# A change to a kernel

A Trainium2 kernel in raw Bass. Each change is traced through the code before it is run; then its result is given, and at the end why.

## The inputs

From the reference program:

~~~python
D_MODEL = 1024
BATCH = 1
SEQ = 256
DEPTH = 2
DEC_BATCH = 1
DEC_SEQ = 256
PAST_LEN = 128
GRID_W = 64
Q_BLOCK = 128
ROPE_THETA = 10000.0
EPS = 1e-6
N_HEADS_A = 8
N_KV_HEADS_A = 2
HEAD_DIM_A = 64
N_HEADS_B = 8
QK_NOPE_DIM = 64
QK_ROPE_DIM = 32
V_DIM_B = 64
Q_LORA = 256
KV_LORA = 128
WIDTH_A = N_HEADS_A * HEAD_DIM_A
WIDTH_B = N_HEADS_B * V_DIM_B
D_MIX = WIDTH_A + WIDTH_B
KV_WIDTH_A = N_KV_HEADS_A * HEAD_DIM_A
D_IN = WIDTH_A + 2 * KV_WIDTH_A + Q_LORA + KV_LORA + QK_ROPE_DIM
D_FF = 2816
CONV_W = 3
N_MOD = 6
kernel_name = "hybrid_gqa_mla_convffn_encoder"
_drawn_inputs = setup_inputs
def setup_inputs(seed: int = 0) -> dict:
    key = jax.random.key(seed)
    ks = jax.random.split(key, 24)
    f32 = jnp.float32
    def nrm(k, shape, scale):
        return jax.random.normal(k, shape, f32) * scale
    def gain(k, shape):
        return 1.0 + 0.02 * jax.random.normal(k, shape, f32)
    return {
        "x_prompt": nrm(ks[0], (BATCH, SEQ, D_MODEL), 1.0),
        "x_sample": nrm(ks[1], (DEC_BATCH, DEC_SEQ, D_MODEL), 1.0),
        "c_prompt": nrm(ks[2], (BATCH, D_MODEL), 1.0),
        "c_sample": nrm(ks[3], (DEC_BATCH, D_MODEL), 1.0),
        "w_ada": nrm(ks[4], (DEPTH, D_MODEL, N_MOD * D_MODEL), 0.02),
        "b_ada": nrm(ks[5], (DEPTH, N_MOD * D_MODEL), 0.01),
        "g_attn": gain(ks[6], (DEPTH, D_MODEL)),
        "w_in": nrm(ks[7], (DEPTH, D_MODEL, D_IN), D_MODEL ** -0.5),
        "g_q_a": gain(ks[8], (DEPTH, HEAD_DIM_A)),
        "g_k_a": gain(ks[9], (DEPTH, HEAD_DIM_A)),
        "g_cq": gain(ks[10], (DEPTH, Q_LORA)),
        "w_uq": nrm(ks[11], (DEPTH, Q_LORA, N_HEADS_B * (QK_NOPE_DIM + QK_ROPE_DIM)), Q_LORA ** -0.5),
        "g_ckv": gain(ks[12], (DEPTH, KV_LORA)),
        "w_ukv": nrm(ks[13], (DEPTH, KV_LORA, N_HEADS_B * (QK_NOPE_DIM + V_DIM_B)), KV_LORA ** -0.5),
        "g_out_a": gain(ks[14], (DEPTH, WIDTH_A)),
        "g_out_b": gain(ks[15], (DEPTH, WIDTH_B)),
        "w_o": nrm(ks[16], (DEPTH, D_MIX, D_MODEL), D_MIX ** -0.5),
        "g_ffn": gain(ks[17], (DEPTH, D_MODEL)),
        "w_up": nrm(ks[18], (DEPTH, D_MODEL, 2 * D_FF), D_MODEL ** -0.5),
        "conv_w": nrm(ks[19], (DEPTH, CONV_W, 2 * D_FF), CONV_W ** -0.5),
        "conv_b": nrm(ks[20], (DEPTH, 2 * D_FF), 0.01),
        "w_down": nrm(ks[21], (DEPTH, D_FF, D_MODEL), D_FF ** -0.5),
        "g_final": gain(ks[22], (D_MODEL,)),
    }
def setup_inputs(seed=0):
    import zlib
    import numpy as np
    out = dict(_drawn_inputs(seed))
    spreads = {}
    factors = {'g_attn': 8.0,
     'g_q_a': 8.0,
     'g_k_a': 8.0,
     'g_cq': 8.0,
     'g_ckv': 6.842,
     'g_out_a': 7.082,
     'g_out_b': 7.209,
     'g_ffn': 5.532,
     'conv_b': 8.0,
     'g_final': 2.821}
    for name, (base, spread) in spreads.items():
        noise = np.random.default_rng([zlib.crc32(name.encode()), seed]).standard_normal(out[name].shape)
        drawn = base * np.exp(spread * noise) if base else spread * noise
        out[name] = __import__('jax').numpy.asarray(drawn.astype(out[name].dtype))
    for name, factor in factors.items():
        out[name] = (out[name] * factor).astype(out[name].dtype)
    return out
~~~

## The kernel

This version passes the check below. Parts that the changes do not touch are left out, as marked.

~~~python
from contextlib import ExitStack
import concourse.bass as bass
import numpy as np
from concourse import mybir
F32 = mybir.dt.float32
F32R = mybir.dt.float32r
ALU = mybir.AluOpType
ACT = mybir.ActivationFunctionType
AX_X = mybir.AxisListType.X
P = 128
D_MODEL = 1024
DEPTH = 2
SEQ = 256
NSEQ = 2
T = NSEQ * SEQ
TT = T // P
KD = D_MODEL // P
# ... lines 18 to 21 left out
HD = 64
# ... lines 23 to 25 left out
QK_B = NOPE + ROT
Q_LORA = 256
KV_LORA = 128
D_FF = 2816
FT = D_FF // P
N_MOD = 6
# ... lines 32 to 39 left out
SLOT = 1024
RING = 4
# ... lines 42 to 53 left out
SLOTS = _at
ROUNDS = SLOTS // RING
# ... lines 56 to 59 left out
PC_GCQ = PC_GOUT + KD
PC_GCKV = PC_GCQ + 2
PC_BADA = PC_GCKV + 1
PC_CW = PC_BADA + N_MOD * KD
PC_CB = PC_CW + 3 * 2 * FT
NPC = PC_CB + 2 * FT
SHIFT_A, SCALE_A, GATE_A, SHIFT_F, SCALE_F, GATE_F = range(N_MOD)
UNITS = [("a", s, p + 4 * g, g == 0) for s in range(NSEQ) for p in range(4) for g in range(2)]
# ... lines 68 to 87 stand in the diff
NORM_A_AT = 24
# ... lines 89 to 96 stand in the diff
    take("rstd1", 6)
    for c in range(len(CHUNKS)):
        for t in range(TT):
            take(("proj", c, t), t)
    for j in range(3):
        take(("lat", j), 4 + j)
    for s in range(4):
        for t in range(TT):
            take(("uq", s, t), t)
# ... lines 106 to 112 stand in the diff
        if i + 1 < NU and UNITS[i + 1][3]:
            take(("qt", i + 1), 4 + pairs % 2)
            pairs += 1
        if 0 <= i < NU:
            take(("s", i), i % 3)
        if 0 <= i - LAG_P < NU:
            take(("pt", i - LAG_P), 3)
        if 0 <= i - LAG_O < NU:
# ... lines 121 to 151 stand in the diff
        def sem(name):
            return ctx.enter_context(nc.semaphore(name))
        def put(name, shape, dt=F32, at=None):
            size = 4 * int(np.prod(shape[1:]))
            if at is None:
                at = base[0]
                base[0] += (size + 31) // 32 * 32
            return nc.alloc_sbuf_tensor_at(name, shape, dt, offset=at)
# ... lines 160 to 163 left out
        at_act = base[0]
        a_hi = put("a_hi", [P, 8, T], F32R)
        a_lo = put("a_lo", [P, 8, T], F32R)
        w_raw = put("w_raw", [P, RING, SLOT])
# ... lines 168 to 174 stand in the diff
        o_sb = put("o_sb", [P, TT, D_MODEL])
        rstd_diag = put("rstd_diag", [P, TT, P])
# ... lines 177 to 183 stand in the diff
        gfin = put("gfin", [P, KD])
        tab = put("tab", [P, 2, 2 * (HD + ROT)])
        ident = put("ident", [P, P])
        ones = put("ones", [P, P])
# ... lines 188 to 194 stand in the diff
        st_qk = put("st_qk", [P, 2, 40])
        st_o = put("st_o", [P, 2, 8])
# ... lines 197 to 206 left out
        ct_hi = put("ct_hi", [P, 3, T], F32R, at=at_act)
        ct_lo = put("ct_lo", [P, 3, T], F32R, at=at_act + 6144)
        prob = put("prob", [P, 3, 2, SEQ], at=at_act + 2048)
        prob_t = put("prob_t", [P, 2, 2, SEQ], at=at_act + 16384)
# ... lines 211 to 218 stand in the diff
        sq_qk = put("sq_qk", [P, TT, 4 * HD], at=at_o)
        rope_tmp = put("rope_tmp", [P, TT, 4 * HD], at=at_o + 4096)
        junk = put("junk", [P, 512], at=at_o + 14336)
        u_sb = put("u_sb", [P, 2, 2, T], at=at_proj)
        sil = put("sil", [P, 2, T], at=at_proj + 8192)
        af = put("af", [P, 2, T], at=at_proj + 12288)
        ps = ctx.enter_context(nc.psum_tensor("ps", [P, 8, 512], F32))
# ... lines 226 to 231 left out
        c_landed = sem("c_landed")
        shift0_landed = [sem(f"shift0_landed{k}") for k in range(2)]
        row_ready = sem("row_ready")
        loaded = sem("loaded")
        raw_landed = [sem(f"raw_landed{j}") for j in range(RING)]
        raw_free = sem("raw_free")
        hi_done = sem("hi_done")
        split_done = sem("split_done")
# ... lines 240 to 248 stand in the diff
        ssum_ready = sem("ssum_ready")
        diag_ready = sem("diag_ready")
# ... lines 251 to 286 left out
        def n_use(L, key):
            return USE[L][key][1]
        def wait_full(eng, L, key, plus=0):
            eng.wait_ge(full[bank(key)], n_use(L, key) + 1 + plus)
        def wait_free(eng, L, key, plus=0):
            n = n_use(L, key) + plus
            if type(n) is not int or n > 0:
                eng.wait_ge(free[bank(key)], n)
        def rot_view(ap, f):
# ... lines 296 to 301 stand in the diff
                sp.wait_ge(ada_used, 8 * n_vec + kt + 1)
                sp.dma_start(ada_raw[:, kt % 4, :], ada_slots[8 * n_vec + kt]).then_inc(ada_landed[kt % 4], 16)
            def load_round(L, r):
                for j in range(RING):
# ... lines 306 to 316 stand in the diff
                sp.dma_start(x[:, 4 * half:4 * half + 4, :], x_t[:, 4 * half:4 * half + 4, :]).then_inc(loaded, 16)
            sp.dma_start(par[:], params).then_inc(loaded, 16)
            sp.dma_start(gqk[:], g_qk).then_inc(loaded, 16)
            sp.dma_start(gfin[:], g_fin).then_inc(loaded, 16)
            sp.dma_start(tab[:], tables).then_inc(loaded, 16)
            sp.dma_start(ident[:], ident_d).then_inc(loaded, 16)
# ... lines 323 to 329 left out
            for k in range(KD):
                sp.wait_ge(y_done, k + 1)
                sp.dma_start(y_t[:, k, :], x[:, k, :]).then_inc(stored, 16)
            sp.wait_ge(stored, 16 * KD)
        @block.gpsimd
        def _(pool):
# ... lines 336 to 351 left out
            for L in range(DEPTH):
# ... lines 353 to 357 left out
                pool.wait_ge(free[bank(wait_b)], n_use(L, wait_b) + 1)
# ... lines 359 to 364 left out
                for t in range(TT):
                    nc.gpsimd.tensor_tensor(qb[:, t, :, NOPE:], qb[:, t, :, NOPE:],
                                            cos_b[:, t % 2:t % 2 + 1, :].broadcast_to([P, HEADS, ROT]), ALU.mult)
                    nc.gpsimd.tensor_copy(kb[:, t, :, NOPE:], kr_rot[:, t:t + 1, :].broadcast_to([P, HEADS, ROT]))
                nc.gpsimd.drain()
# ... lines 370 to 386 stand in the diff
        def _(pe):
            mm = nc.tensor.matmul
            pe.sem_inc(slot_free, RING - 1)
            def slot(L, s):
                pe.wait_ge(split_done, L * SLOTS + s + 1)
                return s % RING
            def product(out, stat, mov, first, last, release=0):
                hh = mm(out, stat[0], mov[0], start=first, stop=False)
                hl = mm(out, stat[0], mov[1], start=False, stop=False)
                if release >= 1:
                    hh.then_inc(slot_free, 1)
# ... lines 398 to 417 stand in the diff
            def norm_sums(L, half):
                n = 2 * L + half
                last_norm = L == DEPTH
                next_key = None if last_norm else [("proj", 0, 0), ("up", 0, 0, 0)][half]
                used = USES[6] if last_norm else n_use(L, f"norm{half + 1}")
                pe.wait_ge(ssum_ready, n + 1)
                if used > 0:
                    pe.wait_ge(free[6], used)
                for t in range(TT):
                    last = mm(ps[:, 6, t:t + 1], ssum[:, t * P:t * P + P], ones[:, 0:1], start=True, stop=True)
                last.then_inc(full[6], 1)
# ... lines 429 to 431 left out
                pe.wait_ge(free[6], used + 1)
# ... lines 433 to 435 left out
                last.then_inc(full[6], 1)
# ... lines 437 to 454 left out
            def down_tile(L, g, m, ks, release):
                key = ("down", g, m)
                n = GROUPS[g]
                j = slot(L, S_DOWN[g] + m)
                if 0 in ks:
                    wait_free(pe, L, key)
                for k in ks:
                    if m == 0:
                        pe.wait_ge(a_ready, L * FT + sum(GROUPS[:g]) + k + 1)
                    last = product(ps[:, bank(key), :], [r[:, j, k * P:k * P + P] for r in (w_hi, w_lo)],
                                   [r[:, k, :] for r in (a_hi, a_lo)], k == 0, k == n - 1, release * int(k == ks[0]))
                if n - 1 in ks:
                    last.then_inc(full[bank(key)], 1)
            pe.wait_ge(const_ready, 1)
            pe.wait_ge(c_ready, 1)
            for k in range(KD):
                if k % 4 == 0:
                    pe.wait_ge(shift0_landed[k // 4], 16)
                for b in range(2):
                    last = mm(ps[0:NSEQ, b, :], cact[:, k, :], shift0[:, k, b * 512:(b + 1) * 512], start=(k == 0),
                              stop=(k == KD - 1))
                    if k == KD - 1:
                        last.then_inc(full[b], 1)
            pe.wait_ge(loaded, 16 * N_LOADS)
            pe.wait_ge(row_ready, 1)
            for j in range(KD):
# ... lines 481 to 487 stand in the diff
                    if c == len(CHUNKS) - 1:
                        pe.wait_ge(lat_ready, L + 1)
                        for j in range(3):
# ... lines 491 to 493 left out
                            last.then_inc(full[4 + j], 1)
                    halves = [0, 0]
                    def part(k, t, first, last, release=0):
                        j = halves[k // 4]
                        w = [r[:, j, (k % 4) * width:(k % 4 + 1) * width] for r in (w_hi, w_lo)]
                        st = [r[:, k, t * P:t * P + P] for r in (h_hi, h_lo)]
# ... lines 500 to 511 left out
                    else:
                        for t in range(TT):
# ... lines 514 to 518 left out
                            last.then_inc(full[t], 1)
                width = 2 * QK_B
                for s in range(4):
# ... lines 522 to 524 left out
                    for t in range(TT):
# ... lines 526 to 530 left out
                        last.then_inc(full[t], 1)
                pe.wait_ge(ct_ready, 3 * L + 3)
                for s in range(2):
                    j = slot(L, S_UKV + s)
                    for t in range(TT):
# ... lines 536 to 542 stand in the diff
                    last = nc.tensor.transpose(ps[:, 7, t * P:t * P + P], proj[:, t, C_K:C_K + P], ident[:])
                last.then_inc(full[7], 1)
                for i in range(-1, NU + LAG_O):
                    if i + 1 < NU and UNITS[i + 1][3]:
                        group, s, h, _ = UNITS[i + 1]
# ... lines 548 to 559 left out
                        last.then_inc(full[b], 1)
# ... lines 561 to 563 left out
                    if 0 <= i < NU:
                        group, s, h, _ = UNITS[i]
# ... lines 566 to 570 left out
                        for q in range(2):
                            if group == "a":
                                o = 64 * (h // 4)
                                st, mv = qk_t[o:o + 64, buf, q * P:q * P + P], ka_t[o:o + 64, s * SEQ:(s + 1) * SEQ]
                            else:
                                st, mv = qk_t[0:QK_B, buf, q * P:q * P + P], qk_t[0:QK_B, buf, SEQ:2 * SEQ]
                            last = mm(ps[:, i % 3, q * SEQ:(q + 1) * SEQ], st, mv, start=True, stop=True)
                        last.then_inc(full[i % 3], 1)
                    if 0 <= i - LAG_P < NU:
# ... lines 580 to 587 left out
                        last.then_inc(full[3], 1)
                    if 0 <= i - LAG_O < NU:
                        u = i - LAG_O
                        group, s, h, _ = UNITS[u]
# ... lines 592 to 602 left out
                        last.then_inc(full[b], 1)
# ... lines 604 to 606 left out
                    output_transposes(L, k)
                for m in range(2):
# ... lines 609 to 620 stand in the diff
                    if g == 0:
                        peeled = 1
                        for k in range(KD):
                            pe.wait_ge(h_ready, 16 * L + 8 + k + 1)
                            for j in range(2):
                                key = ("up", 0, 0, j)
                                if k == 0:
                                    slot(L, S_UP[0] + j)
                                    wait_free(pe, L, key)
# ... lines 630 to 632 left out
                                if k == KD - 1:
                                    last.then_inc(full[bank(key)], 1)
                        for j in range(2, RING):
                            key = ("up", 0, 1, j - 2)
                            slot(L, S_UP[0] + j)
                            wait_free(pe, L, key)
# ... lines 639 to 641 left out
                            last.then_inc(full[bank(key)], 1)
                    with pe.Fori(peeled, n // 2) as it:
                        for e in range(2):
                            for half in range(2):
                                key = ("up", g, e, half)
                                pe.wait_ge(split_done, 4 * it + (L * SLOTS + S_UP[g] + 2 * e + half + 1))
                                wait_free(pe, L, key, it)
                                j = (S_UP[g] + 2 * e + half) % RING
                                for k in range(KD):
                                    last = product(ps[:, bank(key), :],
# ... lines 652 to 665 stand in the diff
        def _(act):
            A = nc.scalar.activation
# ... lines 668 to 672 left out
            def root_of_norm(n_full, n):
                act.wait_ge(full[6], n_full)
                A(root[:], ps[:, 6, 0:TT], ACT.Sqrt, bias=eps[:], scale=1.0 / D_MODEL)
                nc.scalar.drain()
                act.sem_inc(free[6], 1)
                act.sem_inc(root_ready, 1)
            def make_h(L, half):
                sh, sc = (SHIFT_A, SCALE_A) if half == 0 else (SHIFT_F, SCALE_F)
                act.wait_ge(mod_ready, max(ADA_NUMBER[(L, sc)], ADA_NUMBER.get((L, sh), 0)) + 2)
                for k in range(KD):
                    n = 16 * L + 8 * half + k
                    act.wait_ge(xn_ready, n + 1)
                    if n >= 2:
# ... lines 686 to 693 stand in the diff
                A(sq_x[:, n % 2, :], x[:, k, :], ACT.Square).then_inc(sq_ready, 1)
# ... lines 695 to 702 left out
            def stats(g, s):
                for t in (2 * s, 2 * s + 1):
                    A(junk_o[:], o_sb[:, t, 512 * g:512 * g + 512], ACT.Square, scale=512 ** -0.5,
                      accum_out=st_o[:, 0, 2 * t + g:2 * t + g + 1])
                    nc.scalar.drain()
            def group_root(g):
                A(st_o[:, 1, g::2], st_o[:, 0, g::2], ACT.Sqrt, bias=eps[:]).then_inc(o_root, 1)
            def output_hi(L, k):
# ... lines 711 to 718 stand in the diff
                if k >= 2:
                    act.wait_ge(sq_q, k - 1)
                square_x(k, k)
            for b in range(2):
                act.wait_ge(full[b], 1)
# ... lines 724 to 726 left out
            for b in range(2):
                act.sem_inc(free[b], 1)
            for s in range(3):
                split_hi(0, s)
            for L in range(DEPTH):
# ... lines 732 to 734 left out
                for c, (col, width) in enumerate(CHUNKS):
                    for t in range(TT):
                        wait_full(act, L, ("proj", c, t))
                        nc.scalar.copy(proj[:, t, col:col + width], ps[:, t, 0:width]).then_inc(free[t], 1)
                    if c == 1:
                        nc.scalar.drain()
                        for t in range(TT):
                            A(junk[:, 0:Q_LORA], proj[:, t, C_CQ:C_CQ + Q_LORA], ACT.Square, scale=Q_LORA ** -0.5,
                              accum_out=st_lat[:, 0, t:t + 1])
                            nc.scalar.drain()
                            A(junk[:, 0:KV_LORA], proj[:, t, C_CKV:C_CKV + KV_LORA], ACT.Square,
                              scale=KV_LORA ** -0.5, accum_out=st_lat[:, 0, 4 + t:5 + t])
                            nc.scalar.drain()
                        A(st_lat[:, 1, :], st_lat[:, 0, :], ACT.Sqrt, bias=eps[:]).then_inc(lat_sq, 1)
                    if c >= 2:
# ... lines 750 to 755 left out
                        A(qk_stat(1, h0, nh), qk_stat(0, h0, nh), ACT.Sqrt, bias=eps[:],
                          scale=1.0 / HD).then_inc(qk_root, 1)
                    if c == len(CHUNKS) - 2:
                        for j in range(3):
                            wait_full(act, L, ("lat", j))
                            A(ct_hi[:, j, :], ps[:, 4 + j, :], ACT.Identity,
                              scale=par[:, L, PC_GCQ + j:PC_GCQ + j + 1]).then_inc(ct_hi_ready, 1)
# ... lines 763 to 789 left out
                for i in range(-1, NU):
# ... lines 791 to 804 left out
                    if i >= 0:
# ... lines 806 to 809 left out
                        for q in range(2):
                            A(prob[:, i % 3, q, :], ps[:, i % 3, q * SEQ:(q + 1) * SEQ], ACT.Exp,
                              bias=nmx[:, i, q:q + 1], scale=d ** -0.5, accum_out=sme[:, i, q:q + 1])
# ... lines 813 to 815 left out
                        if i in STATS_AT_UNIT:
                            g, s = STATS_AT_UNIT[i]
                            key = ("o", 16 * g + 8 * s + 7)
# ... lines 819 to 842 left out
                for g, n in enumerate(GROUPS):
                    first = sum(GROUPS[:g])
                    with act.Fori(0, n // 2) as it:
                        for e in range(2):
                            tile = L * FT + first + e
                            for half in range(2):
                                ft = 2 * it + (half * FT + first + e)
                                key = ("up", g, e, half)
                                act.wait_ge(full[bank(key)], it + (n_use(L, key) + 1))
                                A(u_sb[:, e, half, :], ps[:, bank(key), :], ACT.Identity,
                                  bias=par[:, L, bass.ds(ft + PC_CB, 1)],
                                  scale=par[:, L, bass.ds(ft + (PC_CW + 2 * FT), 1)]).then_inc(mid_tap, 1)
                            act.wait_ge(taps_done, 2 * it + (tile + 1))
                            A(sil[:, e, :], u_sb[:, e, 1, :], ACT.Silu).then_inc(sil_ready, 1)
                            act.wait_ge(af_ready, 2 * it + (tile + 1))
                            nc.scalar.copy(a_hi[:, bass.ds(2 * it + e, 1), :], af[:, e:e + 1, :]).then_inc(a_hi_ready, 1)
# ... lines 859 to 876 left out
            root_of_norm(USES[6] + 1, 2 * DEPTH)
# ... lines 878 to 925 stand in the diff
                V.reciprocal(rstd[:], root[:])
                V.drain()
                for t in range(TT):
                    V.tensor_scalar(rstd_diag[:, t, :], ident[:], rstd[:, t:t + 1], None, ALU.mult)
                V.drain()
                dve.sem_inc(diag_ready, 1)
            def normalise(L, half):
                root_diagonals(2 * L + half)
                wait_full(dve, L, f"rstd{half + 1}")
# ... lines 935 to 939 left out
                for k in range(KD):
                    V.tensor_tensor(xn[:, k % 2, :], x[:, k, :], ps[:, 6, :], ALU.mult).then_inc(xn_ready, 1)
                    if k == KD - 1:
                        V.drain()
                        dve.sem_inc(free[6], 1)
# ... lines 945 to 956 left out
            def output_lo(L, k):
# ... lines 958 to 962 left out
                dve.sem_inc(free[k % 4], 1)
# ... lines 964 to 969 left out
            def update_x(L, key, k, v, plus=0, done=True):
                wait_full(dve, L, key, plus)
# ... lines 972 to 980 stand in the diff
                dve.sem_inc(free[bank(key)], 1)
# ... lines 982 to 999 stand in the diff
                    g = gqk[:, L, w:w + 1, :]
                    V.tensor_tensor(cg[:, w], cos_a, g.broadcast_to([P, 2, HD]), ALU.mult)
# ... lines 1002 to 1026 left out
                for n, (w, h0, nh) in enumerate(QK_BLOCKS, len(QK_BLOCKS) * L):
# ... lines 1028 to 1057 left out
                    if n % len(QK_BLOCKS) == 1:
                        for j in range(3):
                            dve.wait_ge(ct_hi_ready, 3 * L + j + 1)
                            V.scalar_tensor_tensor(out=ct_lo[:, j, :], in0=ps[:, 4 + j, :],
                                                   scalar=par[:, L, PC_GCQ + j:PC_GCQ + j + 1],
                                                   in1=ct_hi[:, j, :].bitcast(F32), op0=ALU.mult, op1=ALU.subtract)
                            V.drain()
                            dve.sem_inc(free[4 + j], 1)
# ... lines 1066 to 1073 stand in the diff
                        wait_full(dve, L, ("s", i))
                        V.tensor_reduce(out=mx[:, i, :], in_=ps[:, i % 3, :].rearrange("p (q k) -> p q k", q=2),
                                        op=ALU.max, axis=AX_X)
                        V.drain()
                        V.tensor_scalar(nmx[:, i, :], mx[:, i, :], -d ** -0.5, None, ALU.mult).then_inc(max_ready, 1)
                    if 0 <= i - LAG_P < NU:
# ... lines 1080 to 1086 left out
                        dve.sem_inc(free[3], 1)
                        dve.sem_inc(pt_ready, 1)
                    if 0 <= i - LAG_O < NU:
                        u = i - LAG_O
                        group, s, h, _ = UNITS[u]
# ... lines 1092 to 1094 left out
                        V.tensor_tensor(o_sb[:, 2 * s:2 * s + 2, col:col + HD],
                                        ps[:, b, 0:2 * HD].rearrange("p (q d) -> p q d", q=2),
                                        rin[:, u, :].rearrange("p (q o) -> p q o", o=1).broadcast_to([P, 2, HD]),
                                        ALU.mult).then_inc(free[b], 1)
# ... lines 1099 to 1102 left out
                for k in range(LAG_O - 1, KD // 2 - 1):
                    output_lo(L, k)
# ... lines 1105 to 1111 stand in the diff
                for m in range(KD):
                    update_x(L, ("wo", m), m, GATE_A)
                    if m >= 1:
                        add_square(n_sq + m - 1)
# ... lines 1116 to 1122 stand in the diff
                    def tile(i, quad):
                        e = i % 2
                        at = 4 * quad + (first + i)
                        for half in range(2):
                            key = ("up", g, i, half)
                            b = bank(key)
                            dve.wait_ge(mid_tap, 8 * quad + (2 * (L * FT + first + i) + half + 1))
# ... lines 1130 to 1137 left out
                            dve.sem_inc(free[b], 1)
# ... lines 1139 to 1144 left out
                        lo_at = bass.ds(4 * quad + i, 1)
                        V.tensor_tensor(a_lo[:, lo_at, :], af[:, e:e + 1, :], a_hi[:, lo_at, :].bitcast(F32),
                                        ALU.subtract).then_inc(a_ready, 1)
# ... lines 1148 to 1154 stand in the diff
                    n_sq = 2 * KD + 2 * KD * L
                    for m in range(KD):
                        update_x(L, ("down", g, m), m, GATE_F, done=g == len(GROUPS) - 1)
# ... lines 1158 to 1164 stand in the diff
            dve.wait_ge(full[6], USES[6] + 2)
# ... lines 1166 to 1172 stand in the diff
def QT_BUF(u):
    return _block_of(u) % 2
# ... lines 1175 to 1194 left out
def _pack(inp):
    f = {k: np.asarray(v) for k, v in inp.items()}
    xs = np.concatenate([f["x_prompt"].reshape(SEQ, D_MODEL), f["x_sample"].reshape(SEQ, D_MODEL)], 0)
# ... lines 1198 to 1206 stand in the diff
    order = []
    base_cq = wa + 2 * kva
    order += list(range(base_cq, base_cq + Q_LORA + KV_LORA + ROT))
# ... lines 1210 to 1226 left out
    up = by_column_tile(f["w_up"], KD)
# ... lines 1228 to 1235 left out
    par = [_columns(f["g_attn"], KD), _columns(f["g_ffn"], KD),
           _columns(f["g_out_a"], KD // 2), _columns(f["g_out_b"], KD // 2),
           _columns(f["g_cq"], 2), _columns(f["g_ckv"], 1), _columns(f["b_ada"], N_MOD * KD),
# ... lines 1239 to 1245 stand in the diff
    return {k: np.ascontiguousarray(v) for k, v in ins.items()}
def kernel(**inputs):
# ... lines 1248 to 1252 left out
    y = nc.dram_tensor("y_t", (P, KD, T), F32, kind="ExternalOutput").ap()
# ... lines 1254 to 1257 left out
~~~

## The check

Each version is built for the chip and then run in the instruction-level simulator with its race detector on. The run must end, and the outputs must be finite and agree with the reference within bounds. A version can fail by a data race, a semaphore race, a deadlock, NaN or inf, wrong values, a read of memory that it has not written, or a refusal by the build. The simulator fills memory that was never written with NaN and refuses most reads of bytes that still belong to an earlier tile.

## Change 1, to the kernel above

~~~diff
--- before.py
+++ after.py
@@ -68,20 +68,17 @@
 UNITS += [("b", s, h, True) for s in range(NSEQ) for h in range(HEADS)]
 NU = len(UNITS)
 QK_BLOCKS = [(0, 0, 4), (0, 4, 4), (1, 8, 2)]
-STAGES = ["in", "attn", "wo", "up0", "down0", "up1", "down1", "up2"]
-def stage_vectors(L):
-    out = {"attn": (L, SCALE_F), "up0": (L, GATE_F)}
-    if L == 0:
-        out.update({"in": (L, GATE_A), "attn": (L, SHIFT_F), "wo": (L, SCALE_F)})
-    if L + 1 < DEPTH:
-        out.update({"down0": (L + 1, SHIFT_A), "up1": (L + 1, SCALE_A), "down1": (L + 1, GATE_A), "up2": (L + 1, SHIFT_F)})
-    return out
-ORDER = [(0, SCALE_A)] + [stage_vectors(L)[st] for L in range(DEPTH) for st in STAGES if st in stage_vectors(L)]
+ADA_FIRST = (0, SCALE_A)
+ADA_STAGES = {0: {"in": [(0, GATE_A)], "attn": [(0, SHIFT_F)], "wo": [(0, SCALE_F)], "up0": [(0, GATE_F)],
+                  "down0": [(1, SHIFT_A)], "up1": [(1, SCALE_A)], "down1": [(1, GATE_A)], "up2": [(1, SHIFT_F)],
+                  "down2": [(1, SCALE_F)]},
+              1: {"up0": [(1, GATE_F)]}}
+ORDER = [ADA_FIRST] + [v for L in range(DEPTH) for vs in ADA_STAGES[L].values() for v in vs]
 ADA_NUMBER = {v: n for n, v in enumerate(ORDER)}
-ADA_AT_UP = [{0: (0, 1), 1: (2, 3), 2: (4,), 3: (5,), 4: (6,), 5: (7,)}] * 2 + [{0: (0, 1), 1: (2, 3), 2: (4, 5), 3: (6, 7)}]
-ADA_AT_DOWN = [(), (0, 1), (2, 3), (4,), (5, 6), (7,), (), ()]
+ADA_AT_UP = [{i: (i,) for i in range(8)}, {i: (i,) for i in range(8)},
+             {0: (0, 1), 1: (2, 3), 2: (4,), 3: (5,), 4: (6,), 5: (7,)}]
+ADA_AT_DOWN = [(0, 1), (2,), (3,), (4,), (5,), (6,), (7,), ()]
 LAG_P, LAG_O = 2, 3
-ADA_VECTOR_E = 3
 NORM_WARM = (8, 14)
 WARM_UP = {-1: 14, 0: 12, 1: 8, 2: 6}
 STATS_AT_UNIT = {12: (0, 0), 20: (0, 1), 28: (1, 0)}
@@ -89,8 +86,6 @@
 def plan_banks(L, count):
     use = {}
     def take(key, bank):
-        if key[0] == "mod" and key[1] not in stage_vectors(L):
-            return
         use[key] = (bank, count[bank])
         count[bank] += 1
     take("norm1", 6)
@@ -106,7 +101,6 @@
     for s in range(2):
         for t in range(TT):
             take(("ukv", s, t), t)
-    take(("mod", "in"), 7)
     take("kat", 7)
     pairs = 0
     for i in range(-1, NU + LAG_O):
@@ -121,31 +115,25 @@
             take(("o", i - LAG_O), 6 + (i - LAG_O) % 2)
     for k in range(KD):
         take(("ot", k), k % 4)
-    take(("mod", "attn"), 7)
     for m in range(KD):
         take(("wo", m), 4 + m % 2)
-    take(("mod", "wo"), 7)
     take("norm2", 6)
     take("rstd2", 6)
     for g, n in enumerate(GROUPS):
         for i in range(n):
             take(("up", g, i, 0), 2 * (i % 2))
             take(("up", g, i, 1), 2 * (i % 2) + 1)
-        take(("mod", f"up{g}"), 7)
         for m in range(KD):
             take(("down", g, m), 4 + m % 2)
-        take(("mod", f"down{g}"), 7)
     return use
-USES = [1, 1, 0, 0, 0, 0, 0, 2]
+USES = [1, 1, 0, 0, 0, 0, 0, 1]
 USE = [plan_banks(L, USES) for L in range(DEPTH)]
 def ada_rounds(L):
-    out = {3: 4, 4: 4, 7: 4, 8: 4}
     if L == 0:
-        out.update({1: 4, 2: 4, 5: 4, 6: 4})
-    if L + 1 < DEPTH:
-        out.update({10: 4, 11: 4, 13: 4, 14: 2, 15: 2, 16: 4, 17: 4, 19: 4, 20: 4})
-    return out
-def encoder_kernel(nc, x_t, c_t, w_slots, ada_slots, params, g_qk, g_fin, tables, ident_d, y_t):
+        return {1: 4, 2: 4, 3: 4, 4: 4, 5: 4, 6: 4, 7: 3, 8: 3, 9: 2, 10: 4, 11: 4, 12: 2, 13: 2, 14: 2, 15: 2,
+                16: 4, 17: 4, 18: 2, 19: 3, 20: 3, 21: 4, 22: 4}
+    return {7: 3, 8: 3, 9: 2}
+def encoder_kernel(nc, x_t, c_t, c_rows, w_slots, shift_slots, ada_slots, params, g_qk, g_fin, tables, ident_d, y_t):
     ctx = ExitStack()
     with ctx:
         base = [16512]
@@ -168,7 +156,8 @@
         w_hi = put("w_hi", [P, RING, SLOT], F32R)
         w_lo = put("w_lo", [P, RING, SLOT], F32R)
         ada_raw = put("ada_raw", [P, 4, SLOT])
-        ada_acc = put("ada_acc", [P, NSEQ, SLOT])
+        c_all = put("c_all", [P, NSEQ, SLOT])
+        ada_prod = put("ada_prod", [P, SLOT])
         at_proj = base[0]
         proj = put("proj", [P, TT, D_IN])
         at_o = base[0]
@@ -177,7 +166,7 @@
         rstd = put("rstd", [P, TT])
         root = put("root", [P, TT])
         ssum = put("ssum", [P, T])
-        mod = put("mod", [P, N_MOD, KD, NSEQ])
+        mod = put("mod", [P, DEPTH, N_MOD, KD, NSEQ])
         cact = put("cact", [P, KD, NSEQ])
         par = put("par", [P, DEPTH, NPC])
         gqk = put("gqk", [P, DEPTH, 2, HD])
@@ -188,7 +177,6 @@
         eps = put("eps", [P, 1])
         kr_tmp = put("kr_tmp", [P, TT, ROT])
         kr_rot = put("kr_rot", [P, TT, ROT])
-        shift_row = put("shift_row", [NSEQ, SLOT])
         cg = put("cg", [P, 2, 2, HD])
         sg_t = put("sg_t", [P, 2, 2, HD])
         st_lat = put("st_lat", [P, 2, 8])
@@ -211,8 +199,8 @@
         qk_t = put("qk_t", [P, 2, T], at=at_act + 20480)
         ka_t = put("ka_t", [P, T], at=at_act + 24576)
         qb_tmp = put("qb_tmp", [P, TT, HEADS, ROT], at=at_act + 26624)
-        ada_part = put("ada_part", [P, SLOT], at=at_act + 26624)
         junk_o = put("junk_o", [P, 512], at=at_act)
+        shift_row = put("shift_row", [NSEQ, SLOT], at=at_o)
         xn = put("xn", [P, 2, T], at=at_o)
         hf = put("hf", [P, 2, T], at=at_o + 4096)
         sq_x = put("sq_x", [P, 2, T], at=at_o + 10240)
@@ -240,9 +228,9 @@
         slot_free = sem("slot_free")
         ada_landed = [sem(f"ada_landed{j}") for j in range(4)]
         ada_used = sem("ada_used")
-        acc_ready = sem("acc_ready")
         mod_ready = sem("mod_ready")
         c_ready = sem("c_ready")
+        c_rows_ready = sem("c_rows_ready")
         full = [sem(f"bank_full{b}") for b in range(8)]
         free = [sem(f"bank_free{b}") for b in range(8)]
         const_ready = sem("const_ready")
@@ -296,6 +284,7 @@
             return ap.rearrange("p t (s f d) -> p t s f d", s=2, f=2)[:, :, :, f, :]
         block = ctx.enter_context(nc.Block())
         N_LOADS = 7
+        assert sum(ada_rounds(L).get(r, 0) for L in range(DEPTH) for r in range(ROUNDS)) == KD * (len(ORDER) - 1)
         @block.sync
         def _(sp):
             def load_ada(n_vec, kt):
@@ -306,11 +295,12 @@
                     sp.wait_ge(raw_free, L * SLOTS + RING * r + j + 1)
                     sp.dma_start(w_raw[:, j, :], w_slots[L * SLOTS + RING * r + j]).then_inc(raw_landed[j], 16)
             sp.dma_start(cact[:], c_t).then_inc(c_landed, 16)
+            sp.dma_start(c_all[:], c_rows).then_inc(c_landed, 16)
             for half in range(2):
                 for kt in range(2):
                     load_ada(0, 4 * half + kt)
                 sp.dma_start(shift0[:, 4 * half:4 * half + 4, :],
-                             ada_slots[SHIFT0 + 4 * half:SHIFT0 + 4 * half + 4].rearrange("k p n -> p k n")
+                             shift_slots[4 * half:4 * half + 4].rearrange("k p n -> p k n")
                              ).then_inc(shift0_landed[half], 16)
                 for kt in range(2, 4):
                     load_ada(0, 4 * half + kt)
@@ -370,17 +360,6 @@
                 nc.gpsimd.tensor_tensor(qb[:, :, :, NOPE:], qb[:, :, :, NOPE:], qb_tmp[:], ALU.add)
                 nc.gpsimd.drain()
                 pool.sem_inc(b_ready, 1)
-                n = ADA_NUMBER[stage_vectors(L)["attn"]]
-                pool.wait_ge(ada_used, 4 + KD * n + ADA_VECTOR_E)
-                for kt in range(ADA_VECTOR_E, KD):
-                    pool.wait_ge(ada_landed[kt % 4], 16 * (2 * n + kt // 4 + 1))
-                    for s in range(NSEQ):
-                        nc.gpsimd.tensor_scalar(ada_part[:], ada_raw[:, kt % 4, :], cact[:, kt, s:s + 1], None, ALU.mult)
-                        nc.gpsimd.drain()
-                        nc.gpsimd.tensor_tensor(ada_acc[:, s, :], ada_acc[:, s, :], ada_part[:], ALU.add)
-                        nc.gpsimd.drain()
-                    pool.sem_inc(ada_used, 1)
-                pool.sem_inc(acc_ready, 1)
                 lo_slot((S_WO + 3) % RING, L * SLOTS + S_WO + 3)
                 lo_rounds(L, S_WO // RING + 1, ROUNDS)
         @block.tensor
@@ -398,20 +377,6 @@
                 if release >= 2:
                     hl.then_inc(slot_free, 1)
                 return mm(out, stat[1], mov[0], start=False, stop=last)
-            def sum_mod(L, stage):
-                if L is not None and stage not in stage_vectors(L):
-                    return
-                if L is None:
-                    pe.wait_ge(acc_ready, 1)
-                    pe.wait_ge(free[7], 1)
-                else:
-                    pe.wait_ge(acc_ready, ADA_NUMBER[stage_vectors(L)[stage]] + 1)
-                    wait_free(pe, L, ("mod", stage))
-                for j in range(KD):
-                    for s in range(NSEQ):
-                        last = mm(ps[:, 7, 2 * j + s:2 * j + s + 1], ada_acc[:, s, P * j:P * j + P], ones[:, 0:1],
-                                  start=True, stop=True)
-                last.then_inc(full[7], 1)
             def keep_warm(b, count):
                 for _ in range(count):
                     mm(ps[:, b, 0:P], ones[:], ones[:], start=True, stop=True)
@@ -481,7 +446,6 @@
                 last = nc.tensor.transpose(ps[:, 7, 2 * j:2 * j + 2], shift_row[:, j * P:(j + 1) * P],
                                            ident[0:NSEQ, 0:NSEQ])
             last.then_inc(full[7], 1)
-            sum_mod(None, None)
             for L in range(DEPTH):
                 norm_sums(L, 0)
                 for c, (col, width) in enumerate(CHUNKS):
@@ -536,7 +500,6 @@
                         wait_free(pe, L, ("ukv", s, t))
                         product(ps[:, t, :], [r[:, 2, t * P:t * P + P] for r in (ct_hi, ct_lo)],
                                 [r[:, j, 0:512] for r in (w_hi, w_lo)], True, True, int(t == 0)).then_inc(full[t], 1)
-                sum_mod(L, "in")
                 wait_free(pe, L, "kat")
                 pe.wait_ge(qk_ready, len(QK_BLOCKS) * (L + 1))
                 for t in range(TT):
@@ -609,12 +572,10 @@
                     out_tile(L, m, range(KD // 2), int(m == 0))
                 for k in range(KD // 2, KD):
                     output_transposes(L, k)
-                sum_mod(L, "attn")
                 for m in range(2):
                     out_tile(L, m, range(KD // 2, KD), int(m == 1))
                 for m in range(2, KD):
                     out_tile(L, m, range(KD), 1)
-                sum_mod(L, "wo")
                 norm_sums(L, 1)
                 for g, n in enumerate(GROUPS):
                     peeled = 0
@@ -652,14 +613,11 @@
                                                    [r[:, j, k * P:k * P + P] for r in (w_hi, w_lo)],
                                                    [r[:, k, :] for r in (h_hi, h_lo)], k == 0, k == KD - 1, int(k == 0))
                                 last.then_inc(full[bank(key)], 1)
-                    sum_mod(L, f"up{g}")
                     for m in range(2):
                         down_tile(L, g, m, range(n - 1), int(m == 0))
                     for m in range(2):
                         down_tile(L, g, m, range(n - 1, n), int(m == 1))
                     for m in range(2, KD):
-                        if m == KD - 1:
-                            sum_mod(L, f"down{g}")
                         down_tile(L, g, m, range(n), 1)
             norm_sums(DEPTH, 0)
         @block.scalar
@@ -686,8 +644,8 @@
                         act.wait_ge(h_ready, n - 1)
                     for s in range(NSEQ):
                         c = slice(s * SEQ, (s + 1) * SEQ)
-                        A(hf[:, k % 2, c], xn[:, k % 2, c], ACT.Identity, bias=mod[:, sh, k, s:s + 1],
-                          scale=mod[:, sc, k, s:s + 1])
+                        A(hf[:, k % 2, c], xn[:, k % 2, c], ACT.Identity, bias=mod[:, L, sh, k, s:s + 1],
+                          scale=mod[:, L, sc, k, s:s + 1])
                     nc.scalar.drain()
                     nc.scalar.copy(h_hi[:, k, :], hf[:, k % 2, :]).then_inc(h_hi_ready, 1)
             def square_x(k, n):
@@ -711,8 +669,9 @@
                 wait_full(act, L, ("ot", k))
                 A(h_hi[:, k, :], ps[:, k % 4, :], ACT.Identity,
                   scale=par[:, L, PC_GOUT + k:PC_GOUT + k + 1]).then_inc(ot_hi_ready, 1)
-            act.wait_ge(c_landed, 16)
+            act.wait_ge(c_landed, 32)
             A(cact[:], cact[:], ACT.Silu).then_inc(c_ready, 1)
+            A(c_all[:], c_all[:], ACT.Silu).then_inc(c_rows_ready, 1)
             act.wait_ge(loaded, 16 * N_LOADS)
             act.wait_ge(const_ready, 1)
             for k in range(KD):
@@ -878,48 +837,32 @@
         @block.vector
         def _(dve):
             V = nc.vector
-            def ada_number(L, stage):
-                return ADA_NUMBER[stage_vectors(L)[stage]]
-            def ada_slots_of(L, stage, kts):
-                if stage not in stage_vectors(L):
-                    return
-                n = ada_number(L, stage)
-                for kt in kts:
-                    if kt == 0:
-                        ada_start(n)
-                    ada_slot(n, kt)
-            def ada_start(n):
-                if n >= 1:
-                    dve.wait_ge(mod_ready, n + 1)
-                V.memset(ada_acc[:], 0.0)
-                V.drain()
-            def ada_slot(n, kt):
-                dve.wait_ge(ada_landed[kt % 4], 16 * (2 * n + kt // 4 + 1))
+            def ada_slots_of(L, stage, js):
+                for v in ADA_STAGES[L].get(stage, ()):
+                    for j in js:
+                        ada_slot(ADA_NUMBER[v], j)
+            def ada_slot(n, j):
+                dve.wait_ge(ada_landed[j % 4], 16 * (2 * n + j // 4 + 1))
+                L, v = ORDER[n]
                 for s in range(NSEQ):
-                    V.scalar_tensor_tensor(out=ada_acc[:, s, :], in0=ada_raw[:, kt % 4, :], scalar=cact[:, kt, s:s + 1],
-                                           in1=ada_acc[:, s, :], op0=ALU.mult, op1=ALU.add)
+                    V.scalar_tensor_tensor(out=ada_prod[:], in0=ada_raw[:, j % 4, :], scalar=1.0, in1=c_all[:, s, :],
+                                           op0=ALU.mult, op1=ALU.mult, accum_out=mod[:, L, v, j, s:s + 1])
                 V.drain()
                 dve.sem_inc(ada_used, 1)
-                if kt == KD - 1:
-                    dve.sem_inc(acc_ready, 1)
-            def ada_finish(L, stage):
-                if stage in stage_vectors(L):
-                    dve.wait_ge(full[7], n_use(L, ("mod", stage)) + 1)
-                    finish(*stage_vectors(L)[stage])
-            def finish(L, v):
+                if j == KD - 1:
+                    finish(L, v, mod[:, L, v, :, :])
+            def finish(L, v, total):
+                m = mod[:, L, v, :, :]
                 bias = par[:, L, PC_BADA + v * KD:PC_BADA + (v + 1) * KD]
-                V.tensor_tensor(mod[:, v, :, :], ps[:, 7, 0:2 * KD].rearrange("p (k s) -> p k s", s=2),
-                                bias.rearrange("p (k o) -> p k o", o=1).broadcast_to([P, KD, NSEQ]), ALU.add)
+                V.tensor_tensor(m, total, bias.rearrange("p (k o) -> p k o", o=1).broadcast_to([P, KD, NSEQ]), ALU.add)
                 V.drain()
                 if v in (SCALE_A, SCALE_F):
                     g0 = PC_GATTN if v == SCALE_A else PC_GFFN
-                    V.tensor_scalar(mod[:, v, :, :], mod[:, v, :, :], 1.0, None, ALU.add)
+                    V.tensor_scalar(m, m, 1.0, None, ALU.add)
                     V.drain()
-                    V.tensor_tensor(mod[:, v, :, :], mod[:, v, :, :],
-                                    par[:, L, g0:g0 + KD].rearrange("p (k o) -> p k o", o=1).broadcast_to([P, KD, NSEQ]),
-                                    ALU.mult)
+                    V.tensor_tensor(m, m, par[:, L, g0:g0 + KD].rearrange("p (k o) -> p k o", o=1).broadcast_to(
+                        [P, KD, NSEQ]), ALU.mult)
                     V.drain()
-                dve.sem_inc(free[7], 1)
                 dve.sem_inc(mod_ready, 1)
             def root_diagonals(n):
                 dve.wait_ge(root_ready, n + 1)
@@ -972,9 +915,9 @@
                 for s in range(NSEQ):
                     c = slice(s * SEQ, (s + 1) * SEQ)
                     if type(k) is int:
-                        xs, gate = x[:, k, c], mod[:, v, k, s:s + 1]
+                        xs, gate = x[:, k, c], mod[:, L, v, k, s:s + 1]
                     else:
-                        xs, gate = x[:, bass.ds(k, 1), c], mod[:, v, bass.ds(k, 1), s]
+                        xs, gate = x[:, bass.ds(k, 1), c], mod[:, L, v, bass.ds(k, 1), s]
                     V.scalar_tensor_tensor(out=xs, in0=ps[:, bank(key), c], scalar=gate, in1=xs,
                                            op0=ALU.mult, op1=ALU.add)
                 V.drain()
@@ -982,18 +925,18 @@
                 if done:
                     dve.sem_inc(x_upd, 1)
             dve.sem_inc(ada_used, 4)
-            dve.wait_ge(c_ready, 1)
+            dve.wait_ge(c_rows_ready, 1)
             V.memset(ssum[:], 0.0)
-            ada_start(0)
-            for kt in range(KD):
-                ada_slot(0, kt)
+            dve.wait_ge(loaded, 16 * N_LOADS)
+            for j in range(KD):
+                ada_slot(0, j)
             dve.wait_ge(const_ready, 1)
             for k in range(KD):
                 add_square(k)
             dve.sem_inc(ssum_ready, 1)
-            for n, v in enumerate((SHIFT_A, SCALE_A)):
-                dve.wait_ge(full[7], n + 1)
-                finish(0, v)
+            dve.wait_ge(full[7], 1)
+            finish(0, SHIFT_A, ps[:, 7, 0:2 * KD].rearrange("p (k s) -> p k s", s=2))
+            dve.sem_inc(free[7], 1)
             for L in range(DEPTH):
                 normalise(L, 0)
                 for w in range(2):
@@ -1066,8 +1009,7 @@
                             dve.sem_inc(ct_ready, 1)
                         ada_slots_of(L, "in", range(3, 4))
                 ada_slots_of(L, "in", range(4, 8))
-                ada_finish(L, "in")
-                ada_slots_of(L, "attn", range(0, ADA_VECTOR_E))
+                ada_slots_of(L, "attn", range(0, 8))
                 for i in range(NU + LAG_O):
                     if i < NU:
                         d = HD if UNITS[i][0] == "a" else QK_B
@@ -1105,7 +1047,6 @@
                 normalise_group(L, 1)
                 for k in range(KD // 2 - 1, KD):
                     output_lo(L, k)
-                ada_finish(L, "attn")
                 V.memset(ssum[:], 0.0)
                 V.drain()
                 n_sq = KD + 2 * KD * L
@@ -1116,7 +1057,6 @@
                     ada_slots_of(L, "wo", [m])
                 add_square(n_sq + KD - 1)
                 dve.sem_inc(ssum_ready, 1)
-                ada_finish(L, "wo")
                 normalise(L, 1)
                 for g, n in enumerate(GROUPS):
                     first = sum(GROUPS[:g])
@@ -1148,7 +1088,6 @@
                     for i in range(n):
                         tile(i % 4, i // 4)
                         ada_slots_of(L, f"up{g}", ADA_AT_UP[g].get(i, ()))
-                    ada_finish(L, f"up{g}")
                     if g == len(GROUPS) - 1:
                         V.memset(ssum[:], 0.0)
                         V.drain()
@@ -1158,7 +1097,6 @@
                         if g == len(GROUPS) - 1 and m >= 1:
                             add_square(n_sq + m - 1)
                         ada_slots_of(L, f"down{g}", ADA_AT_DOWN[m])
-                    ada_finish(L, f"down{g}")
                 add_square(n_sq + KD - 1)
                 dve.sem_inc(ssum_ready, 1)
             root_diagonals(2 * DEPTH)
@@ -1166,7 +1104,6 @@
             for k in range(KD):
                 V.scalar_tensor_tensor(out=x[:, k, :], in0=x[:, k, :], scalar=gfin[:, k:k + 1], in1=ps[:, 6, :],
                                        op0=ALU.mult, op1=ALU.mult).then_inc(y_done, 1)
-SHIFT0 = (DEPTH * N_MOD - 1) * KD
 _BLOCKS = [u for u in range(NU) if UNITS[u][3]]
 def _block_of(u):
     return max(n for n, first in enumerate(_BLOCKS) if first <= u)
@@ -1198,9 +1135,10 @@
     x_t = xs.T.reshape(KD, P, T).transpose(1, 0, 2)
     cs = np.concatenate([f["c_prompt"], f["c_sample"]], 0)
     c_t = cs.reshape(NSEQ, KD, P).transpose(2, 1, 0)
-    ada = f["w_ada"].reshape(DEPTH, KD, P, N_MOD, SLOT).transpose(0, 3, 1, 2, 4).reshape(DEPTH * N_MOD * KD, P, SLOT)
-    order = ORDER + [(0, SHIFT_A)]
-    ada = ada.reshape(DEPTH, N_MOD, KD, P, SLOT)[[L for L, _ in order], [v for _, v in order]].reshape(-1, P, SLOT)
+    c_rows = np.broadcast_to(cs.reshape(1, NSEQ, D_MODEL), (P, NSEQ, D_MODEL))
+    shift = f["w_ada"][0].reshape(KD, P, N_MOD, SLOT)[:, :, SHIFT_A]
+    ada = f["w_ada"].reshape(DEPTH, D_MODEL, N_MOD, KD, P).transpose(0, 2, 3, 4, 1)
+    ada = ada[[L for L, _ in ORDER], [v for _, v in ORDER]].reshape(-1, P, SLOT)
     slots = np.zeros((DEPTH, SLOTS, P, SLOT), np.float32)
     w_in = f["w_in"]
     wa, kva = HEADS * HD, KV_HEADS * HD
@@ -1239,7 +1177,8 @@
            _columns(f["conv_w"], 2 * FT).reshape(P, DEPTH, 6 * FT), _columns(f["conv_b"], 2 * FT)]
     gqk = np.stack([f["g_q_a"], f["g_k_a"]], 1)
     ins = {
-        "x_t": x_t, "c_t": c_t, "w_slots": slots.reshape(DEPTH * SLOTS, P, SLOT), "ada_slots": ada,
+        "x_t": x_t, "c_t": c_t, "c_rows": c_rows, "w_slots": slots.reshape(DEPTH * SLOTS, P, SLOT),
+        "shift_slots": shift, "ada_slots": ada,
         "params": np.concatenate(par, -1), "g_qk": np.broadcast_to(gqk, (P, *gqk.shape)),
         "g_fin": _columns(f["g_final"], KD), "tables": _tables(), "ident": np.eye(P, dtype=np.float32),
     }
~~~

### Trace

1. The diff, hunk by hunk.
 - Tables: `stage_vectors` becomes `ADA_STAGES`; `ORDER`, `ADA_AT_UP` and `ADA_AT_DOWN` are rewritten.
 - `plan_banks`: the `("mod", ...)` takes of bank 7 go, `USES[7]` drops from 2 to 1, and `ada_rounds` is new.
 - SBUF: `ada_acc` out, `c_all` and `ada_prod` in, `mod` gains a DEPTH axis, `shift_row` moves to `at_o`, `ada_part` goes.
 - Semaphores: `acc_ready` out, `c_rows_ready` in.
 - SP: an assert, one more load on `c_landed`, and `shift_slots`.
 - Pool: its share of the modulation vector is removed.
 - PE: `sum_mod` and all its calls are removed.
 - ACT: `mod` gets index L, `c_landed` is awaited at 32, and a Silu of `c_all` is added.
 - DVE: `ada_slot` becomes a product with `accum_out`; `finish` takes a `total`; the start now waits for `c_rows_ready` and for `loaded`.
 - Host: `c_rows`, `shift_slots` and transposed `ada_slots`.

2. The assert. `ORDER` holds (0,SCALE_A); nine entries from L=0; one from L=1, so 11. The right side is 8*10 = 80. Rounds for L=0: 1 to 6 give 24, then 3+3+2 = 32, 4+4 = 40, 2*4 = 48, 4+4 = 56, 2+3+3 = 64, 4+4 = 72. L=1 gives 8, so 80. This needs ROUNDS >= 23. The slot map is left out, but wo (8), up (16+16+12) and down (24) make 76 slots or 19 rounds. Five chunks of two slots plus four uq and two ukv slots would make the other four rounds. The assert closes on that reading.

3. `mod_ready`. `finish` of n=0 gives 1, the shift gives 2, and vector n gives n+2. `make_h(0,0)` waits for 2, `make_h(0,1)` for 3+2 = 5, `make_h(1,0)` for 6+2 = 8, `make_h(1,1)` for 9+2 = 11. Each vector finishes on DVE before the normalise that precedes its use. The gates n=1, 4, 7 and 10 finish before `wo` or `down` of their layer. This closes.

4. Bank 7. PE's shift transposes raise `full[7]` to 1, and DVE's `sem_inc(free[7], 1)` follows `finish(0, SHIFT_A, ...)`. With `USES[7]` = 1, `kat` waits for free 1 and signals full 2. No removed take leaves a wait behind.

5. `shift_row` at `at_o` spans 4096 bytes, the same bytes as `xn`. The first `xn` write is in `normalise(0, 0)`, after `dve.wait_ge(full[7], 1)`, which the last transpose raises. The Trainium skill states that matmuls complete in program order, so PE's reads are over. `sq_x` starts at `at_o + 10240`, clear of it. Closed.

6. `c_all`. Two DMAs raise `c_landed` to 32 in all, and ACT waits for 32, the full total. The Silu raises `c_rows_ready` on completion and DVE waits for it before its first read. Closed.

7. Space. `c_all` replaces `ada_acc` (8192), `ada_prod` replaces `shift_row` (4096), and `mod` grows from 384 to 768 bytes. Growth is 384 bytes; part of the list is left out, so the total cannot be formed.

8. `ada_slot` body. For s=0 and s=1 both instructions write `ada_prod[:]` with no drain between them. Is that write after write a race? Nobody reads `ada_prod`, and both walk the same addresses in the same order on one strict FIFO engine. The Trainium skill shows a stale read after a write on this engine but does not say that two such writes can swap. A doubt stays. The accumulators go to different columns of `mod`, and `V.drain()` precedes `finish`.

9. The start, on SP. `load_ada(n_vec, kt)` begins with `sp.wait_ge(ada_used, 8 * n_vec + kt + 1)`. SP issues `c_t` and `c_rows`, then enters `for half in range(2)`.
 half=0: `load_ada(0,0)` needs 1 and `load_ada(0,1)` needs 2; `shift0` is issued; `load_ada(0,2)` needs 3 and `load_ada(0,3)` needs 4; x half 0 raises `loaded` by 16.
 half=1: `load_ada(0,4)` needs `ada_used` >= 5.
 Only after that wait come x half 1 and then, after the loop, `par`, `gqk`, `gfin`, `tab` and `ident`, each with `.then_inc(loaded, 16)`. That is 2 + 5 = 7 loads, matching `N_LOADS = 7`.

10. The start, on DVE. `dve.sem_inc(ada_used, 4)` brings it to 4. DVE then waits for `c_rows_ready` (met), runs the memset of `ssum`, and reaches the new line `dve.wait_ge(loaded, 16 * N_LOADS)`, which is 112. Only after it comes `ada_slot(0, 0)`, whose `dve.sem_inc(ada_used, 1)` gives 5.
 Question: can `loaded` reach 112 while `ada_used` is 4? At that point SP has issued one of the seven loads, so `loaded` stops at 16. SP needs 5 from DVE; DVE needs 112 from SP.

11. Can something else break the circle? The other printed increment of `ada_used` was Pool's `pool.sem_inc(ada_used, 1)`, which the diff removes, and it stood inside the layer loop anyway. The seven loads and their increments are all on SP's own in-order stream behind the wait. In the old code DVE waited only for `c_ready` before `ada_start(0)` and its slots, so slot 0 was consumed and `ada_used` reached 5 without `loaded`. The new wait was put there because `finish` reads `par` inside `ada_slot(0, 7)`, but it stands before slot 0. The circle is complete on every schedule.

12. Others are held too. ACT waits for `loaded` 112 before its squares, and PE waits for the second half of `shift0`, which is issued after `load_ada(0,5)`. Nobody can free SP.

13. Later ring pacing, briefly. Cumulative ada loads after round 10 are 44, needing 40 consumed, which is all of `up0`. After round 17 they are 64, needing 60, which is `down1` through j=3 at m=2, slot 66 of round 16. After round 22 they are 80, needing 76, `down2` j=3 at m=2. These would close.

14. Weighing. The undrained rewrite of `ada_prod` is only a possible complaint, and DVE never executes it, because the wait of step 10 stands in front of the first `ada_slot`. The certain fault is the circle between `sp.wait_ge(ada_used, 5)` and `dve.wait_ge(loaded, 112)`, met in the first microseconds whatever the timing. The forecast is a hang at the start.

Verdict before the run: it deadlocks (chance of passing: 3 in 100).

### Result

The version deadlocked.

~~~text
DeadlockException: Deadlock detected!
simulate(): machine quiescent with 38 timeline(s) still parked — deadlock:
  Core 0: DVE waits for SP, SP waits for DVE.
  The program has branches, so an instruction said to be still to come may never run.
  Core 0: DVE is stuck at I-9124 (EventSemaphore, just before kernel.py:848): loaded (Sem104) is 16 and must be >= 112. SP I-133 (DMACopy, kernel.py:307) would add 16, but comes 5 inst
~~~

## Trying a fix

Steps 9 to 11 found this circle. In the message, `loaded` is 16 and DVE needs 112; SP is the partner, and the text is cut after "comes 5 inst". With SP's order of loads kept, a repair must let DVE run slots 0 to 3 first, yet keep the `loaded` wait before `finish` reads `par`.

~~~diff
--- before.py
+++ after.py
@@ -928,7 +928,8 @@
             dve.wait_ge(c_rows_ready, 1)
             V.memset(ssum[:], 0.0)
+            for j in range(KD - 1):
+                ada_slot(0, j)
             dve.wait_ge(loaded, 16 * N_LOADS)
-            for j in range(KD):
-                ada_slot(0, j)
+            ada_slot(0, KD - 1)
             dve.wait_ge(const_ready, 1)
             for k in range(KD):
~~~

SP's last start load needs `ada_used` 8, which slots 0 to 3 supply, so all seven `loaded` increments can be issued before DVE waits for 112. Slots 4 to 6 need only loads that SP issues by then, and `par` is first read after slot 7. No count or space total changes. The risk is what the hang hid: the undrained rewrites of `ada_prod`, and the sum in `accum_out`. Both look acceptable, so a pass is likely. Chance of passing: 82 in 100.

The patched version failed with a data race.

~~~text
RaceCondition: Single-core race (core 0)
WRITE(ada_prod_59) without proper synchronization with prior op WRITE(ada_prod_59) which is DVE instruction #2, but this WRITE is only synchronized with DVE instructions through #0.
Prior Instruction I-9124 : DVE TensorScalarPtr wait:S[ada_landed0]>=16 out=[dt.float32@ada_prod_59_set:[[1024, 128], [1, 1024]], dt.float32@mod_66_set+16:[[192, 128], [1, 1]]] in=[dt.float32@ada_raw_57_set:[[4096, 128], [1, 1024]], 1, dt.float32@c_all_58_set:[[2048, 128], [1, 1024]]] op0=AluOpType.mult reverse0=False op1=AluOpType.mult reverse1=False apply_transpose=False is_tensor_scalar_addr=False is_scalar_tensor_tensor=True is_tensor_tensor_scan=False negate_second_output=False 
[cut]
~~~

### A second try, on top of the first

The run shows the first fault gone: DVE no longer stops before slot 0, and the race that the hang hid now appears, the one doubted in step 8. The message, cut after its first instruction, names two writes of `ada_prod`. The prior one, I-9124, is DVE #2 and waits on `ada_landed0`; its output is the first column of its vector in `mod` and its input starts `c_all`, so it is the s = 0 product of slot 0. The s = 1 product writes `ada_prod[:]` again, while DVE is synchronised only through #0. `V.drain()` stands after the loop over `s`, so it orders slots but not the two products of one slot. The change set this off by replacing the per-`s` slices of `ada_acc` with one scratch tile. A repair has to order the two writes or keep their bytes apart; a drain inside the loop orders them without spending space on a second tile.

~~~diff
--- before.py
+++ after.py
@@ -848,5 +848,5 @@
                     V.scalar_tensor_tensor(out=ada_prod[:], in0=ada_raw[:, j % 4, :], scalar=1.0, in1=c_all[:, s, :],
                                            op0=ALU.mult, op1=ALU.mult, accum_out=mod[:, L, v, j, s:s + 1])
-                V.drain()
+                    V.drain()
                 dve.sem_inc(ada_used, 1)
                 if j == KD - 1:
~~~

Every product is now followed by a drain before the next write of `ada_prod`, within a slot and between slots. The drain after s = 1 still precedes both `sem_inc(ada_used, 1)` and `finish`, so the release of `ada_raw` and the reads of `mod` stay ordered. No semaphore count or space total changes. What remains unseen is the value that `accum_out` forms and the later ring pacing; recounting the loads against the consumed slots leaves no circle. A pass is likely. Chance of passing: 88 in 100.

The patched version passed the check.

The run confirms the moved wait and the inner drain together, not on a chip. Try 1 had closed the deadlock, but its "Both look acceptable" was wrong for `ada_prod`. Try 2's "leaves no circle" rested on a slot map partly left out. The patch cures both faults and keeps the change. Nothing reads `ada_prod`, so no output depends on the order of its two writes; the inner drain gives the order that the check asks for, and no harm to a chip's outputs from that race is shown. A `[P, NSEQ, SLOT]` scratch would order less, but its 4096 more bytes do not fit in this layout as a tile of its own.

## Why change 1 failed

The first rule is that a wait must not stand before an increment that its own release depends on. It comes from the code and the message. Before the change DVE waited only for `c_ready` ahead of its slots. A chip would be harmed: no engine could raise either semaphore, so the kernel would hang.

The second rule, from the race message, is that two DVE writes of the same bytes of a tile need order between them to pass the check, even when nobody reads them. The per-`s` slices of `ada_acc` had kept them apart.

The trace in hindsight. Steps 9 and 10 decided it, with the right cause. Step 11 is false in "The seven loads and their increments are all on SP's own in-order stream behind the wait": six are behind it; the first half of x was issued before it, as step 10 says. Step 1 is false in "`ada_rounds` is new": the function stood in the old code, and the diff rewrites only its body.

Step 2's "Five chunks of two slots" and step 13's "slot 66 of round 16" rest on left-out lines; the pass of the patched version settles that the assert holds and the later ring pacing does not deadlock. Step 8's doubt, two undrained writes of `ada_prod`, is settled as far as the check goes: once DVE reached them it reported a race, so step 14's "only a possible complaint" was too mild. The patched version drains between them and passes.

To carry over. When a wait for a whole set of loads is added or moved earlier on a consumer, list what the loading queue itself must wait for between those loads. If one of those waits needs the consumer's later increments, put the wait late enough for those increments to come first, but before the first read of the loaded data. When slices become one scratch tile, order its successive writes of the same bytes too, even if nobody reads them.
